# A change to a kernel

A Trainium2 kernel in raw Bass. Each change is traced through the code before it is run; then its result is given, and at the end why.

## The inputs

From the reference program:

~~~python
D_MODEL = 1024
BATCH = 1
SEQ = 512
DEPTH = 2
GRID_W = 64
Q_BLOCK = 128
NORM_EPS = 1e-6
ROPE_THETA = 10000.0
HY_D = 256
HY_ORDER = 2
HY_EMB = 33
HY_BANDS = (HY_EMB - 1) // 2
HY_FILTER_HIDDEN = 64
HY_DECAY_TARGET = 1e-2
HY_FAST_DECAY_PCT = 0.3
HY_SLOW_DECAY_PCT = 1.5
GQA_HEADS = 8
GQA_KV_HEADS = 2
GQA_HEAD_DIM = 64
MLA_HEADS = 4
MLA_Q_RANK = 256
MLA_KV_RANK = 128
MLA_NOPE_DIM = 64
MLA_ROPE_DIM = 32
MLA_V_DIM = 64
D_MIX = HY_D + GQA_HEADS * GQA_HEAD_DIM + MLA_HEADS * MLA_V_DIM
D_FF = 2816
IN_SPLITS = ((HY_ORDER + 1) * HY_D, GQA_HEADS * GQA_HEAD_DIM, GQA_KV_HEADS * GQA_HEAD_DIM,
             GQA_KV_HEADS * GQA_HEAD_DIM, MLA_Q_RANK, MLA_KV_RANK, MLA_ROPE_DIM)
D_IN = 1952
kernel_name = 'hybrid_hyena_gqa_mla_encoder'
F32 = jnp.float32
~~~

The reference program's inputs, by name, type and shape:

~~~text
x: float32 [1, 512, 1024]
mix_pre_norm: float32 [2, 1024]
w_in: float32 [2, 1024, 1952]
hy_conv_w: float32 [2, 3, 768]
hy_conv_b: float32 [2, 768]
hy_filt_w1: float32 [2, 33, 64]
hy_filt_b1: float32 [2, 64]
hy_filt_freq1: float32 [2, 64]
hy_filt_w2: float32 [2, 64, 64]
hy_filt_b2: float32 [2, 64]
hy_filt_freq2: float32 [2, 64]
hy_filt_w3: float32 [2, 64, 1024]
hy_skip: float32 [2, 2, 256]
gqa_q_norm: float32 [2, 64]
gqa_k_norm: float32 [2, 64]
mla_q_a_norm: float32 [2, 256]
mla_w_uq: float32 [2, 256, 384]
mla_kv_a_norm: float32 [2, 128]
mla_w_ukv: float32 [2, 128, 512]
hy_out_norm: float32 [2, 256]
gqa_out_norm: float32 [2, 512]
mla_out_norm: float32 [2, 256]
w_out: float32 [2, 1024, 1024]
mix_post_norm: float32 [2, 1024]
ffn_pre_norm: float32 [2, 1024]
w_up: float32 [2, 1024, 5632]
ffn_conv_w: float32 [2, 3, 5632]
ffn_conv_b: float32 [2, 5632]
w_down: float32 [2, 2816, 1024]
ffn_post_norm: float32 [2, 1024]
~~~

## The kernel

This version passes the check below. Parts that the changes do not touch are left out, as marked.

~~~python
from contextlib import ExitStack
import concourse.bass as bass
import numpy as np
from concourse import mybir
F32 = mybir.dt.float32
F32R = mybir.dt.float32r
ACT = mybir.ActivationFunctionType
ALU = mybir.AluOpType
AX = mybir.AxisListType
P = 128
DM, T, DEPTH = 1024, 512, 2
DC = DM // P
# ... lines 13 to 15 left out
HD, HEMB, HHID = 256, 33, 64
GH, GKV, GD = 8, 2, 64
MH, MQR, MKVR, MN, MR, MV = 4, 256, 128, 64, 32, 64
MD = MN + MR
DFF = 2816
FC = DFF // P
D_IN = 3 * HD + GH * GD + 2 * GKV * GD + MQR + MKVR + MR
NF = T // 2
WIN = -(-D_IN // P)
C_Q = 3 * HD // P
C_K = C_Q + GH * GD // P
C_V = C_K + 1
# ... lines 28 to 39 left out
PM = {}
# ... lines 41 to 52 left out
class Chain:
    def __init__(self, eng, sem):
        self.eng, self.sem, self.n = eng, sem, 0
    def do(self, ins):
        ins.then_inc(self.sem, 1)
        self.n += 1
    def join(self):
        self.eng.wait_ge(self.sem, self.n)
def build(nc, a, out):
    ctx = ExitStack()
    with ctx:
        def sb(name, shape, dt=F32, scope=ctx):
            return scope.enter_context(nc.sbuf_tensor(name, shape, dt))
        def sem(name):
            return ctx.enter_context(nc.semaphore(name))
        xT = sb("xT", [P, DC, T])
        raw = sb("raw", [P, 2, ITEM * P])
        wh = sb("wh", [P, 2, ITEM * P], F32R)
        wl = sb("wl", [P, 2, ITEM * P], F32R)
# ... lines 72 to 78 stand in the diff
        rr = sb("rr", [P, 2, T])
        sq = sb("sq", [P, 2, T])
        acc = sb("acc", [P, T])
        yt = sb("yt", [P, 2, T])
        pad = sb("pad", [P, 2, T + 2])
        cv = sb("cv", [P, 2, T])
        pm = sb("pm", [P, DEPTH * PML])
        h2 = sb("h2", [P, T + 4])
        w3 = sb("w3", [P, DEPTH, 4 * HD])
        eps = sb("eps", [P, 1])
        nm = sb("nm", [P, 2, TC])
        den = sb("den", [P, 2, 2, TC])
# ... lines 91 to 116 left out
        qf = sb("qf", [P, GH // 2, T])
        ka = sb("ka", [P, GKV, T], F32R)
        kb = sb("kb", [P, GKV, T], F32R)
        vg = sb("vg", [P, TC, GKV * GD])
# ... lines 121 to 152 left out
                ukl = sb("ukl", [P, T], F32R, s2)
            yh = sb("yh", [P, DC, T], F32R, s)
            yl = sb("yl", [P, DC, T], F32R, s)
            mkf = sb("mkf", [P, MH, T], F32, s)
            mv = sb("mv", [P, TC, MH * MV], F32, s)
            probT1 = sb("probT1", [P, TC, T], F32, s)
            qpe = sb("qpe", [P, T], F32, s)
            krs = sb("krs", [P, T], F32, s)
        probT = [probT0[:], probT1[:], uc[:, 2:6, :]]
        ysave = probT0
        groot = [rbc[:], cv[:, 1, :], rbc[:]]
        ps = ctx.enter_context(nc.psum_tensor("ps", [P, 8, T], F32))
# ... lines 165 to 171 stand in the diff
                "ysq", "ysq_used", "ycopy", "stat_post", "rms_post", "t_ready",
                "evac", "conv1", "conv_done", "nsq", "nstat", "nstd", "nrm", "nperm", "roped", "vtr", "vcopy", "khi", "klo",
                "fc_mm", "fc_done", "fd_mm", "fd_copy", "fd_done",
                "ha_mm", "hu_copy", "he_mm", "ho_mm", "he_copy", "h_prod", "hc_mm", "h_done",
                "q2hi", "q2lo", "s_tile", "nmax", "p_ready", "pt_tile", "pt_act", "pt_dve", "pv", "den_inv", "inv_wide",
                "inv_tile", "inv_copy", "y_pair", "q_roped",
                "mhi", "mlo", "b7_full", "b7_free",
                "gsq", "gsq_used", "gstat", "gstd", "y_norm", "ygh", "ygl",
                "f_evac", "f_conv1", "f_conv", "f_gelu", "f_prod", "f_hi", "f_lo",
                "o_tr", "o_copy", "dve_self", "act_self"):
            S[name] = sem(name)
        dve_self = S["dve_self"]
        block = ctx.enter_context(nc.Block())
        def one(w, lay):
            return w[bass.ds(lay, 1)]
        SQ_BANKS = [(2, 6), (0, 1)]
        STAT_BANK = [0, 2]
# ... lines 189 to 194 stand in the diff
        B7_SECOND = {1: 2, 3: 4, 5: 5, 6: 6, 7: 8}
        B7_FIRST[7] = 7
        B7_STAT = 5
        HEADS = GH + MH
        PAIRS = HEADS // 2
        SCALE = MD ** -0.5
        @block.sync
        def _(sp):
            tok = a["x"].rearrange("b (c p) d -> p (b c) d", p=P)
            sp.dma_start(ident[:], a["c_ident"]).then_inc(S["ident_in"], 16)
            w_in = a["w_in"].rearrange("l (c p) n -> l p c n", p=P)
            w_out = a["w_out"].rearrange("l (c p) n -> l p c n", p=P)
            w_up = a["w_up"].rearrange("l (c p) n -> l p c n", p=P)
            w_down = a["w_down"].rearrange("l (c p) n -> l p c n", p=P)
            def item(lay, n, src, tiles=ITEM, cols=P):
                slot = item.slot
                item.slot = 1 - slot
                sp.wait_ge(S["lo_ready"], lay * ITEMS + n + 1)
# ... lines 213 to 218 stand in the diff
            x_quarter(0)
            sp.dma_start(zT[:], a["c_z"]).then_inc(S["fconst_in"], 16)
            sp.dma_start(fw1[:], a["hy_filt_w1"].rearrange("l k n -> k l n")).then_inc(S["fconst_in"], 16)
            for i, n in enumerate(("hy_filt_b1", "hy_filt_freq1", "hy_filt_b2", "hy_filt_freq2")):
                sp.dma_start(fst[i:i + 1, :], a[n].rearrange("(o l) n -> o (l n)", o=1)).then_inc(S["fconst_in"], 16)
            x_quarter(1)
            x_quarter(2)
            item(0, 0, w_in[0:1, :, :, 0:P])
            x_quarter(3)
            sp.wait_ge(S["const_ok"], 1)
            for l in range(DEPTH):
                at = slice(l * HHID, (l + 1) * HHID)
                sp.dma_start(fw2[at, at], a["hy_filt_w2"][l]).then_inc(S["fw2_in"], 16)
            stage = pstage[:].rearrange("p (l t) n -> p t l n", t=3)
            g0 = PM["g_out"]
            rows = [(PM["mix_pre"], 0, a["mix_pre_norm"]), (PM["hy_w"], 0, a["hy_conv_w"].rearrange("l k n -> l (k n)")),
# ... lines 235 to 239 left out
                    (0, 1, a["ffn_conv_w"][:, 0, :]), (2 * FC, 1, a["ffn_conv_w"][:, 1, :]),
                    (0, 2, a["ffn_conv_w"][:, 2, :]), (2 * FC, 2, a["ffn_conv_b"])]
            for row, tile, v in rows:
                sp.dma_start(stage[row:row + v.shape[1] // P, tile, :, :],
                             v.rearrange("l (k p) -> k l p", p=P)).then_inc(S["par_in"], 16)
            for n, m in (("gqa_q_norm", "gq"), ("gqa_k_norm", "gk")):
                for half in range(2):
                    sp.dma_start(stage[PM[m]:PM[m] + 1, 0, :, half * GD:(half + 1) * GD],
                                 a[n].rearrange("(o l) n -> o l n", o=1)).then_inc(S["par_in"], 16)
            item(0, 1, w_in[0:1, :, :, P:2 * P])
            for l in range(DEPTH):
# ... lines 251 to 257 stand in the diff
            for lay in range(DEPTH):
                sp.wait_ge(S["x_new"], lay * 2 * DC + DC)
                sp.dma_start(win[:], a["c_win"]).then_inc(S["filt_in"], 16)
                for i in range(2, 4):
                    item(lay, i, w_in[bass.ds(lay, 1), :, :, i * P:(i + 1) * P])
                sp.dma_start(TF[:], a["c_tf"]).then_inc(S["tab_in"], 16)
                sp.dma_start(TI[:], a["c_ti"]).then_inc(S["tab_in"], 16)
# ... lines 265 to 273 stand in the diff
                    sp.dma_start(uqr[:, c, 0:MH * MN].rearrange("p (h n) -> p h n", h=MH), uq[c, :, :, 0:MN]
                                 ).then_inc(S["mla_in"], 16)
                    for half in range(2):
                        at, n0 = MH * (MN + half * MR // 2), MN + half * MR // 2
                        sp.dma_start(uqr[:, c, at:at + MH * MR // 2].rearrange("p (h n) -> p h n", h=MH),
                                     uq[c, :, :, n0:n0 + MR // 2]).then_inc(S["mla_in"], 16)
                uk = a["mla_w_ukv"][lay].rearrange("p (h two n) -> two p h n", h=MH, two=2)
                for two in range(2):
                    sp.dma_start(ukr[:, two * MH * MN:(two + 1) * MH * MN].rearrange("p (h n) -> p h n", h=MH), uk[two]
                                 ).then_inc(S["mla_in"], 16)
                for i in range(2):
                    item(lay, I_OUT + i, w_out[bass.ds(lay, 1), :, :, i * P:(i + 1) * P])
                sp.wait_ge(S["evac"], lay * WIN + WIN)
                for half in range(2):
                    to, src = MN + half * MR // 2, MN + (1 - half) * MR // 2
                    sp.dma_start(krs[to:to + MR // 2, :], kr[src:src + MR // 2, :]).then_inc(S["kr_in"], 16)
                for i in range(2, 4):
                    item(lay, I_OUT + i, w_out[bass.ds(lay, 1), :, :, i * P:(i + 1) * P])
                sp.wait_ge(S["roped"], lay * 6 + 6)
                for hh in range(MH):
                    sp.dma_start(mkf[MN:MD, hh, :], kr[MN:MD, :]).then_inc(S["mk_in"], 16)
                sp.wait_ge(S["q_roped"], lay + 1)
                for hh in range(MH):
                    for half in range(2):
                        to, src = MN + half * MR // 2, (half * MH + hh) * MR // 2
                        sp.dma_start(mqf[to:to + MR // 2, hh, :], qpe[src:src + MR // 2, :]).then_inc(S["mq_in"], 16)
# ... lines 300 to 314 left out
            for c in range(0, DC, 2):
                cols = slice(c * P, (c + 2) * P)
                sp.wait_ge(S["o_copy"], c + 2)
                sp.dma_start(res[:, :, cols], xout[:, :, cols]).then_inc(S["out_sem"], 16)
            sp.wait_ge(S["out_sem"], 16 * (DC // 2))
        @block.gpsimd
        def _(pool):
# ... lines 322 to 334 left out
            def add(lay, b):
                for c in range(1, DC):
                    pool.wait_ge(S["t_ready"], (lay * 2 + b) * DC + c + 1)
                    nc.gpsimd.tensor_tensor(xT[:, c, :], xT[:, c, :], tb[:, c, :], ALU.add).then_inc(S["x_new"], 1)
# ... lines 339 to 342 left out
            for lay in range(DEPTH):
# ... lines 344 to 346 left out
                def q_lo(h):
                    half = h % 2
                    rows, other = slice(half * GD, (half + 1) * GD), slice((1 - half) * GD, (2 - half) * GD)
                    pool.wait_ge(S["q2hi"], lay * GH + h + 1)
                    nc.gpsimd.tensor_tensor(q2[other, half, :], qf[rows, h // 2, :], q2[rows, half, :].bitcast(F32),
# ... lines 352 to 366 left out
                add(lay, 0)
# ... lines 368 to 370 left out
                add(lay, 1)
        @block.scalar
        def _(act):
# ... lines 374 to 380 left out
            def inverse_root(dst, tmp, src, width, bias=True):
                if bias:
                    C.do(A(tmp, src, ACT.Ln, bias=eps[:, 0:1], scale=1.0 / width))
                else:
                    C.do(A(tmp, src, ACT.Ln))
                C.join()
                return A(dst, tmp, ACT.Exp, scale=-0.5 if bias else -1.0)
# ... lines 388 to 411 left out
            def post(lay, b):
                act.wait_ge(S["stat_post"], lay * 2 + b + 1)
                inverse_root(rr[:, 0, :], std[:], ps[:, STAT_BANK[b], :], DM).then_inc(S["rms_post"], 1)
# ... lines 415 to 435 left out
            for lay in range(DEPTH):
# ... lines 437 to 444 left out
                def squares(i, src):
# ... lines 446 to 450 left out
                    A(sq[:, k % 2, :], src, ACT.Square).then_inc(S["nsq"], 1)
                def root(k, width):
                    if k:
                        act.wait_ge(S["nrm"], lay * 7 + k)
                    act.wait_ge(S["nstat"], lay * 7 + k + 1)
                    inverse_root(rr[:, 0, :], std[:], ps[:, ROOT_BANK[k], :], width).then_inc(S["nstd"], 1)
                def khi():
                    act.wait_ge(S["roped"], lay * 6 + 5)
                    for kv in range(GKV):
                        rows = slice(kv * GD, (kv + 1) * GD)
                        for half in range(2):
                            A(ka[half * GD:(half + 1) * GD, kv, :], cv[rows, 0, :], ACT.Copy, scale=GD ** -0.5).then_inc(S["khi"], 1)
                def q_hi(h):
                    rows = slice((h % 2) * GD, (h % 2 + 1) * GD)
                    if h >= 2:
                        act.wait_ge(S["s_tile"], lay * 4 * HEADS + 4 * (h - 1))
                    A(q2[rows, h % 2, :], qf[rows, h // 2, :], ACT.Copy).then_inc(S["q2hi"], 1)
                def filt_copy(k):
# ... lines 469 to 471 left out
                    A(yt[:, 0, :], ps[:, 4 + 2 * (k % 2), :], ACT.Copy).then_inc(S["fd_copy"], 1)
# ... lines 473 to 481 left out
                for t in range(WIN):
# ... lines 483 to 487 left out
                    if 0 <= i < C_Q:
                        conv1(i)
                    if C_Q <= i < C_K:
                        squares(i, qf[:, i - C_Q, :])
                    if i == C_K:
                        squares(i, cv[:, 0, :])
# ... lines 494 to 497 left out
                    if C_Q <= t - 2 <= C_K:
                        root(t - 2 - C_Q, GD)
# ... lines 500 to 510 left out
                    if t == C_K + 4:
# ... lines 512 to 515 left out
                        act.wait_ge(S["mla_in"], (lay + 1) * 16 * 8)
                        for dst, src in ((uqh, uqr), (ukh, ukr)):
                            A(dst[:], src[:], ACT.Copy).then_inc(S["mhi"], 1)
                act.wait_ge(S["h_done"], lay * 2 + 2)
                act.wait_ge(S["nrm"], lay * 7 + 6)
                A(cqh[:], cq[:], ACT.Copy).then_inc(S["mhi"], 1)
                def group_square(k):
                    g = 0 if k < 2 else 1 if k < 6 else 2
                    src, _, _, c0 = GROUPS[g]
                    if k >= 2:
                        act.wait_ge(S["gsq_used"], lay * DC + k - 1)
                    A(sq[:, k % 2, :], src[:, k - c0, :], ACT.Square).then_inc(S["gsq"], 1)
                def group_root(g):
# ... lines 529 to 531 left out
                    inverse_root(groot[g], cv[:, 0, :], ps[:, 7, :], GROUPS[g][2] * P).then_inc(S["gstd"], 1)
                    act.wait_ge(S["gstd"], lay * 3 + g + 1)
                def group_hi(g):
                    src, _, n, c0 = GROUPS[g]
                    for c in range(n):
                        act.wait_ge(S["y_norm"], lay * DC + c0 + c + 1)
                        A(yh[:, c0 + c, :], src[:, c, :], ACT.Copy).then_inc(S["ygh"], 1)
# ... lines 539 to 551 left out
                def inv_wide(p):
# ... lines 553 to 555 left out
                    A(std[:].rearrange("p (c h d) -> p h c d", c=TC, h=2), inv[:].unsqueeze(3).to_broadcast([P, 2, TC, GD]),
                      ACT.Copy).then_inc(S["inv_wide"], 1)
                def inv_copy(p):
# ... lines 559 to 561 left out
                    A(rr[:, p % 2, :], ps[:, 4, :], ACT.Copy).then_inc(S["inv_copy"], 1)
# ... lines 563 to 566 left out
                for h in range(HEADS):
# ... lines 568 to 584 left out
                    if h == 1:
                        act.wait_ge(S["nrm"], lay * 7 + 7)
# ... lines 587 to 626 left out
                for j in range(FC):
                    r = lay * FC + j
                    def tap(k):
                        act.wait_ge(S["f_evac"], r * 2 + k + 1)
                        A(cv[:, k, :], pad[:, k, 1:T + 1], ACT.Identity,
# ... lines 632 to 638 left out
                    A(gact[:], cv[:, 0, :], ACT.Gelu_apprx_tanh).then_inc(S["f_gelu"], 1)
# ... lines 640 to 660 left out
        def _(pe):
            mm = nc.tensor.matmul
            def filt_layer(k):
                w, x = (fw1[:].rearrange("k l n -> k (l n)"), zT[:]) if k == 0 else (fw2[:], h1[:])
                mm(ps[:, 6, :], w, x, start=True, stop=True).then_inc(S["f_mm"], 1)
# ... lines 666 to 690 left out
            def x_stat(q):
                pe.wait_ge(S["xsq_used"], q * DC + DC)
                mm(ps[:, SQ_BANKS[q % 2][0], :], ones[:], acc[:], start=True, stop=True).then_inc(S["xstat"], 1)
            def stat_post(lay, b):
                pe.wait_ge(S["ysq_used"], (lay * 2 + b + 1) * (DC - 1))
                pe.wait_ge(S["ycopy"], (lay * 2 + b) * 4 + 4)
                bank = STAT_BANK[b]
                mm(ps[:, bank, :], ones[:], acc[:], start=True, stop=False)
                pe.wait_ge(S["ysq"], (lay * 2 + b + 1) * DC)
                mm(ps[:, bank, :], ones[:], sq[:, (DC - 1) % 2, :], start=False, stop=True).then_inc(S["stat_post"], 1)
            def tiles(lay, n, slot, bank, tile_n, rh, rl, k0, start, stop, cols=P, gate=None, ks=None):
# ... lines 702 to 704 left out
                for k in ks or range(tile_n):
# ... lines 706 to 710 left out
                    mm(ps[0:cols, bank, :], w_hi, x_hi, start=start and k == 0, stop=False)
                    mm(ps[0:cols, bank, :], w_hi, x_lo, start=False, stop=False)
                    ins = mm(ps[0:cols, bank, :], w_lo, x_hi, start=False, stop=stop and k == tile_n - 1)
                if ks is None or ks[-1] == tile_n - 1:
                    ins.then_inc(S["pe_item"], 1)
            def first_pair(lay, q, n, banks):
                def triple(k, slot):
                    at = slice(k * P, (k + 1) * P)
                    mm(ps[:, banks[slot], :], wh[:, slot, at], gh[:, k, :], start=(k == 0), stop=False)
                    mm(ps[:, banks[slot], :], wh[:, slot, at], gl[:, k, :], start=False, stop=False)
                    ins = mm(ps[:, banks[slot], :], wl[:, slot, at], gh[:, k, :], start=False, stop=(k == DC - 1))
# ... lines 722 to 733 left out
            for lay in range(DEPTH):
# ... lines 735 to 742 left out
                def filt_taps(j):
                    par_, c = divmod(j, 2)
                    if j == 0:
                        pe.wait_ge(S["filt_in"], lay * 16 + 16)
# ... lines 747 to 752 left out
                    for d in range(2):
                        lo = t0 + 1 - d
                        ins = mm(ps[:, b + d, :].rearrange("p (o n) -> p o n", o=2), h2[:, lo:lo + 2 * P - 1:2], w[:, d, :, :],
                                 start=True, stop=True)
                    ins.then_inc(S["fc_mm"], 1)
                def filt_spec(k):
                    b = 4 + 2 * (k % 2)
                    if k == 0:
                        pe.wait_ge(S["tab_in"], lay * 32 + 32)
# ... lines 762 to 764 left out
                    src = hsum if k < 2 else hdif
                    for par_ in range(2):
                        for c in range(2):
                            ins = mm(ps[:, b + par_, :], TF[:, par_, c, k * P:(k + 1) * P], src[:, 2 * par_ + c, :],
                                     start=(c == 0), stop=(c == 1))
                        ins.then_inc(S["fd_mm"], 1)
                def h_turn(o):
# ... lines 772 to 776 left out
                    for j in range(4):
                        par_, c = divmod(j, 2)
                        for cc in range(2):
                            t0 = 2 * P * c + par_
                            at = (j % 2) * HD + cc * P
                            ins = nc.tensor.transpose(ps[:, 4 + j // 2, at:at + P], uc[:, cc, t0:t0 + 2 * P - 1:2], ident[:])
                    ins.then_inc(S["ha_mm"], 1)
                def h_forward(o):
                    pe.wait_ge(S["hu_copy"], lay * 2 + o + 1)
                    for par_ in range(2):
                        for k in range(4):
                            b = (6 if par_ == 0 else 4) + k // 2
                            for c in range(2):
                                ins = mm(ps[:, b, (k % 2) * HD:(k % 2 + 1) * HD], TF[:, par_, c, k * P:(k + 1) * P],
                                         ut[:, 2 * par_ + c, :], start=(c == 0), stop=(c == 1))
                        ins.then_inc(S["he_mm" if par_ == 0 else "ho_mm"], 1)
                def h_inverse(o):
                    pe.wait_ge(S["h_prod"], lay * 2 + o + 1)
                    for cc in range(2):
                        for par_ in range(2):
                            spec = fa if par_ == 0 else fb
                            for k in range(4):
                                ri, fc = divmod(k, 2)
                                lo = fc * HD + cc * P
                                ins = mm(ps[:, 6 + cc, par_ * NF:(par_ + 1) * NF], spec[:, ri, lo:lo + P],
                                         TI[:, par_, k, :], start=(k == 0), stop=(k == 3))
# ... lines 803 to 819 stand in the diff
                        if h == 0:
                            if qc == 0:
                                pe.wait_ge(S["evac"], lay * WIN + WIN - 2)
                            if qc == 2:
                                pe.wait_ge(S["nstd"], lay * 7 + 6)
                            if qc == 3:
                                pe.wait_ge(S["vcopy"], lay + 1)
                        else:
                            pe.wait_ge(S["p_ready"], (lay * HEADS + h - 1) * 4 + qc + 1)
                        if h < GH:
                            if qc == 0:
                                pe.wait_ge(S["q2hi"], lay * GH + h + 1)
# ... lines 832 to 835 left out
                            mm(ps[:, qc, :], q2[:, h % 2, cols], ka[:, h // 4, :], start=True, stop=False)
                            mm(ps[:, qc, :], q2[:, h % 2, cols], kb[:, h // 4, :], start=False, stop=True) \
                                .then_inc(S["s_tile"], 1)
                        else:
                            if h == GH and qc == 0:
                                pe.wait_ge(S["b7_free"], lay * len(B7) + B7_STAT)
                                pe.wait_ge(S["mk_in"], (lay + 1) * 16 * MH)
                                pe.wait_ge(S["mq_in"], (lay + 1) * 16 * 2 * MH)
                            mm(ps[:, qc, :], mqf[0:MD, h - GH, cols], mkf[0:MD, h - GH, :], start=True, stop=True) \
                                .then_inc(S["s_tile"], 1)
                first_pair(lay, lay * 2, 0, (0, 1))
                for t in range(2, WIN):
# ... lines 848 to 862 left out
                    if t == WIN - 1:
                        scores(0)
                    item(t)
                    if t == 2:
                        filt_taps(1)
                    if t == 3:
                        filt_taps(2)
                        filt_taps(3)
                    if t == 4:
                        filt_spec(0)
                        filt_spec(1)
                    if t == 10:
# ... lines 875 to 884 stand in the diff
                        for s_ in range(TC):
                            ins = nc.tensor.transpose(ps[:, 3, s_ * P:(s_ + 1) * P], cv[:, 1, s_ * P:(s_ + 1) * P], ident[:])
                        ins.then_inc(S["vtr"], 1)
                    if t == C_MQ + 2:
                        stat(5, [1, 0], ones, 5)
                pe.wait_ge(S["h_done"], lay * 2 + 2)
                stat(6, [1], ones, 7)
                def group(g):
                    n = GROUPS[g][2]
                    if g == 0:
                        pe.wait_ge(S["b7_free"], lay * len(B7) + B7_STAT)
                    else:
# ... lines 897 to 900 left out
                    mm(ps[:, 7, :], ones[:], acc[:], start=True, stop=True).then_inc(S["gstat"], 1)
                def bank7(k):
# ... lines 903 to 914 left out
                    if kind in ("n", "pe"):
                        at = i * P if kind == "n" else MH * MN
                        n, last = 0, 5
                        for c in range(2):
                            for w, x in ((uqh, cqh), (uqh, cql), (uql, cqh)):
                                ins = mm(ps[:, 7, :], w[:, c, at:at + P], x[:, c, :], start=(n == 0), stop=(n == last))
                                n += 1
                    elif kind == "k":
                        for n, (w, x) in enumerate(((ukh, ckh), (ukh, ckl), (ukl, ckh))):
                            ins = mm(ps[:, 7, :], w[:, i * P:(i + 1) * P], x[:], start=(n == 0), stop=(n == 2))
                    else:
                        cols = slice(i * P, (i + 1) * P)
                        for n, (w, x) in enumerate(((ckh, ukh), (ckh, ukl), (ckl, ukh))):
                            ins = mm(ps[:, 7, 0:MH * MV], w[:, cols], x[:, MH * MN:], start=(n == 0), stop=(n == 2))
# ... lines 929 to 943 left out
                def inverses(p):
                    pe.wait_ge(S["inv_wide"], lay * PAIRS + p + 1)
                    for qc in range(TC):
                        at = slice(qc * P, (qc + 1) * P)
                        ins = nc.tensor.transpose(ps[:, 4, at], std[:, at], ident[:])
                    ins.then_inc(S["inv_tile"], 1)
                def values(p):
# ... lines 951 to 956 left out
                    for sc in range(TC):
                        for half in range(2):
                            h = 2 * p + half
                            v = vg[:, sc, (h // 4) * GD:(h // 4 + 1) * GD] if h < GH else mv[:, sc, (h - GH) * MV:(h - GH + 1) * MV]
                            ins = mm(ps[half * GD:(half + 1) * GD, 6, :], v, probT[h % 3][:, sc, :], start=(sc == 0),
# ... lines 962 to 1032 left out
        def _(dve):
            V = Chain(dve, dve_self)
            tt, ts, stt = nc.vector.tensor_tensor, nc.vector.tensor_scalar, nc.vector.scalar_tensor_tensor
            copy = nc.vector.tensor_copy
            def operand_lo(q, off, c):
                dve.wait_ge(S["gh_ready"], q * DC + c + 1)
                stt(out=gl[:, c, :], in0=xT[:, c, :], scalar=pm[:, bass.ds(off + c, 1)], in1=gh[:, c, :].bitcast(F32),
                    op0=ALU.mult, op1=ALU.subtract).then_inc(S["gl_ready"], 1)
            def ysum(lay, b, m):
                dve.wait_ge(S["ysq"], (lay * 2 + b) * DC + m + 1)
                if m == 0:
                    copy(acc[:], sq[:, 0, :]).then_inc(S["ysq_used"], 1)
                else:
                    dve.wait_ge(S["ysq_used"], (lay * 2 + b) * (DC - 1) + m)
                    tt(acc[:], acc[:], sq[:, m % 2, :], ALU.add).then_inc(S["ysq_used"], 1)
            def xsum(q):
                for c in range(DC):
                    dve.wait_ge(S["xsq"], q * DC + c + 1)
                    x2 = ps[:, SQ_BANKS[q % 2][c % 2], :]
                    if c == 0:
                        copy(acc[:], x2).then_inc(S["xsq_used"], 1)
                    else:
                        dve.wait_ge(S["xsq_used"], q * DC + c)
                        tt(acc[:], acc[:], x2, ALU.add).then_inc(S["xsq_used"], 1)
            def step(lay, b, gain, c):
                y = ysave[:, c, :] if c < 4 else ps[:, c, :]
                stt(out=tb[:, c, :], in0=y, scalar=pm[:, bass.ds(lay * PML + (gain + c), 1)], in1=rr[:, 0, :],
                    op0=ALU.mult, op1=ALU.mult).then_inc(S["t_ready"], 1)
                if c == 0:
                    dve.wait_ge(S["t_ready"], (lay * 2 + b) * DC + 1)
                    tt(xT[:, 0, :], xT[:, 0, :], tb[:, 0, :], ALU.add).then_inc(S["x_new"], 1)
            def sine_arg(k):
                dve.wait_ge(S["f_mm"], k + 1)
                x, n = arg[:, 0, :], arg[:, 1, :]
                V.do(ts(x, ps[:, 6, :], fbf[:, 2 * k:2 * k + 1], fbf[:, 2 * k + 1:2 * k + 2], ALU.add, ALU.mult))
                V.join()
                V.do(ts(n, x, 1.0 / (2 * np.pi), MAGIC, ALU.mult, ALU.add))
                V.join()
                V.do(ts(n, n, -MAGIC, None, ALU.add))
                V.join()
                for part in PI2:
                    V.do(stt(out=x, in0=n, scalar=-part, in1=x, op0=ALU.mult, op1=ALU.add))
# ... lines 1075 to 1077 left out
            V.do(copy(fbf[:], ps[:, 5, 0:4]))
# ... lines 1079 to 1085 left out
            for lay in range(DEPTH):
                col = lay * PML
                def par(name, i=0, rows=slice(0, P)):
                    return pm[rows, bass.ds(col + (PM[name] + i), 1)]
                def evac(t, dst, rows=P):
                    dve.wait_ge(S["pe_item"], lay * ITEMS + t + 3)
                    if 2 <= t < C_Q:
                        dve.wait_ge(S["conv_done"], lay * 6 + t - 1)
                    if t == C_MKR:
                        stt(out=dst, in0=ps[0:rows, W_BANK[t], :], scalar=SCALE, in1=rbc[0:rows, :], op0=ALU.mult,
                            op1=ALU.mult).then_inc(S["evac"], 1)
                    else:
                        tt(dst, ps[0:rows, W_BANK[t], :], rbc[0:rows, :], ALU.mult).then_inc(S["evac"], 1)
                def conv(i):
                    dve.wait_ge(S["conv1"], lay * 6 + i + 1)
                    u = uc[:, i, :]
                    V.do(stt(out=u, in0=pad[:, i % 2, 0:T], scalar=par("hy_w", i), in1=u, op0=ALU.mult, op1=ALU.add))
                    V.join()
                    stt(out=u, in0=pad[:, i % 2, 2:T + 2], scalar=par("hy_w", 12 + i), in1=u, op0=ALU.mult,
                        op1=ALU.add).then_inc(S["conv_done"], 1)
                def taps(j):
# ... lines 1107 to 1110 left out
                    for d in range(2):
                        w = win[:, d, j, :].unsqueeze(1).to_broadcast([P, 2, HD])
                        V.do(tt(yt[:, d, :].rearrange("p (o n) -> p o n", o=2),
                                ps[:, b + d, :].rearrange("p (o n) -> p o n", o=2), w, ALU.mult))
                    V.join()
                    V.do(tt(hsum[:, j, :], yt[:, 0, :], yt[:, 1, :], ALU.add))
                    tt(hdif[:, j, :], yt[:, 0, :], yt[:, 1, :], ALU.subtract).then_inc(S["fc_done"], 1)
                    V.join()
                def spectrum(k):
# ... lines 1120 to 1123 left out
                    e_ = yt[:, 0, :].rearrange("p (o n) -> p o n", o=2)
                    V.do(tt(KP[:, ri, :, fc * HD:(fc + 1) * HD], e_, o_, ALU.add))
                    tt(KM[:, ri, :, fc * HD:(fc + 1) * HD], e_, o_, ALU.subtract).then_inc(S["fd_done"], 1)
                def times(x, kk, o, dst):
                    kre = kk[:, 0:1, o, :].to_broadcast([P, 2, T])
                    kim = kk[:, 1:2, o, :].to_broadcast([P, 2, T])
                    V.do(tt(p1[:], x[:], kre, ALU.mult))
                    V.do(tt(p2[:], x[:], kim, ALU.mult))
                    V.join()
                    V.do(tt(dst[:, 0, :], p1[:, 0, :], p2[:, 1, :], ALU.subtract))
                    V.do(tt(dst[:, 1, :], p1[:, 1, :], p2[:, 0, :], ALU.add))
                    V.join()
                def h_first(o):
                    dve.wait_ge(S["he_copy"], lay * 2 + o + 1)
                    dve.wait_ge(S["ho_mm"], lay * 2 + o + 1)
                    V.do(tt(fa[:], ebuf[:], ps[:, 4:6, :], ALU.add))
                    V.do(tt(fb[:], ebuf[:], ps[:, 4:6, :], ALU.subtract))
                    V.join()
                    times(fa, KP, o, ya)
                def h_second(o):
                    times(fb, KM, o, ebuf)
                    V.do(tt(fa[:], ya[:], ebuf[:], ALU.add))
                    tt(fb[:], ya[:], ebuf[:], ALU.subtract).then_inc(S["h_prod"], 1)
                    V.join()
                def h_gate(o):
                    dve.wait_ge(S["hc_mm"], lay * 2 + o + 1)
                    dve.wait_ge(S["conv_done"], lay * 6 + 4 + 2 * o)
                    for cc in range(2):
                        u = uc[:, cc, :].rearrange("p (n two) -> p two n", two=2)
                        y = ps[:, 6 + cc, :].rearrange("p (two n) -> p two n", two=2)
                        V.do(stt(out=u, in0=u, scalar=par("skip", 2 * o + cc), in1=y, op0=ALU.mult, op1=ALU.add))
                    V.join()
                    V.do(tt(uc[:, 0, :], uc[:, 0, :], uc[:, 2 + 2 * o, :], ALU.mult))
                    V.join()
                    tt(uc[:, 1, :], uc[:, 1, :], uc[:, 3 + 2 * o, :], ALU.mult).then_inc(S["h_done"], 1)
                    dve.wait_ge(S["h_done"], lay * 2 + o + 1)
                def norm(k, parts):
                    dve.wait_ge(S["nstd"], lay * 7 + k + 1)
                    for n, (x, g) in enumerate(parts):
                        ins = stt(out=x, in0=x, scalar=g, in1=rr[:, 0, :], op0=ALU.mult, op1=ALU.mult)
                        if n == len(parts) - 1:
                            ins.then_inc(S["nrm"], 1)
                        else:
# ... lines 1167 to 1179 stand in the diff
                        for half in range(2):
                            dve.wait_ge(S["khi"], lay * 4 + 2 * kv + 2)
                            stt(out=kb[half * GD:(half + 1) * GD, kv, :], in0=cv[rows, 0, :], scalar=GD ** -0.5,
                                in1=ka[rows, kv, :].bitcast(F32), op0=ALU.mult, op1=ALU.subtract).then_inc(S["klo"], 1)
                def mla_lo(k):
                    dst, src, hi_ = ((uql, uqr, uqh), (ukl, ukr, ukh), (cql, cq, cqh), (ckl, ckv, ckh))[k]
                    dve.wait_ge(S["mhi"], lay * 4 + k + 1)
                    tt(dst[:], src[:], hi_[:].bitcast(F32), ALU.subtract).then_inc(S["mlo"], 1)
                def maxima(h):
# ... lines 1189 to 1195 stand in the diff
                xsum(lay * 2)
                taps(0)
                dve.wait_ge(S["rbc_ready"], lay * 2 + 1)
                for t in range(WIN):
                    if t == 5:
                        spectrum(2)
                        spectrum(3)
                    if t == 10:
                        h_gate(0)
                    if t == 11:
                        h_first(1)
                    if t == 14:
# ... lines 1208 to 1214 left out
                    elif t < C_Q:
                        evac(t, pad[:, t % 2, 1:T + 1])
                    elif t < C_K:
                        evac(t, qf[:, t - C_Q, :])
                    elif t == C_K:
                        evac(t, cv[:, 0, :])
                    elif t == C_V:
                        evac(t, cv[:, 1, :])
# ... lines 1223 to 1230 left out
                        taps(1)
                    if t == 3:
                        taps(2)
                        taps(3)
                    if 0 <= t - 1 < C_Q:
                        conv(t - 1)
                    if t == 7:
                        h_second(0)
                    if t == 11:
                        h_second(1)
                    if C_Q <= t - 2 < C_K:
                        norm(t - 2 - C_Q, [(qf[:, t - 2 - C_Q, :], par("gq"))])
# ... lines 1243 to 1251 stand in the diff
                    if t == 4:
                        spectrum(0)
                        spectrum(1)
                    if t == 6:
                        h_first(0)
                mla_lo(0)
                mla_lo(2)
                def group_sum(k):
                    g = 0 if k < 2 else 1 if k < 6 else 2
                    dve.wait_ge(S["gsq"], lay * DC + k + 1)
                    if k == GROUPS[g][3]:
                        if g:
                            dve.wait_ge(S["gstat"], lay * 3 + g)
                        copy(acc[:], sq[:, k % 2, :]).then_inc(S["gsq_used"], 1)
                    else:
                        dve.wait_ge(S["gsq_used"], lay * DC + k)
                        tt(acc[:], acc[:], sq[:, k % 2, :], ALU.add).then_inc(S["gsq_used"], 1)
                def group_norm(g):
                    src, _, n, c0 = GROUPS[g]
                    dve.wait_ge(S["gstd"], lay * 3 + g + 1)
                    for c in range(n):
                        stt(out=src[:, c, :], in0=src[:, c, :], scalar=par("g_out", c0 + c), in1=groot[g], op0=ALU.mult,
                            op1=ALU.mult).then_inc(S["y_norm"], 1)
                def group_lo(g):
                    src, _, n, c0 = GROUPS[g]
                    for c in range(n):
                        dve.wait_ge(S["ygh"], lay * DC + c0 + c + 1)
                        tt(yl[:, c0 + c, :], src[:, c, :], yh[:, c0 + c, :].bitcast(F32), ALU.subtract).then_inc(S["ygl"], 1)
# ... lines 1280 to 1284 left out
                def rotate_kr():
                    rows = slice(MN, MD)
                    dve.wait_ge(S["kr_in"], (lay + 1) * 32)
                    V.do(tt(yt[rows, 0, :], kr[rows, :], rope[rows, 2, :], ALU.mult))
                    V.do(tt(yt[rows, 1, :], krs[rows, :], rope[rows, 4, :], ALU.mult))
                    V.join()
                    tt(kr[rows, :], yt[rows, 0, :], yt[rows, 1, :], ALU.add).then_inc(S["roped"], 1)
                    V.join()
                def bank7(k):
                    kind, i = B7[k]
                    dve.wait_ge(S["b7_full"], lay * len(B7) + k + 1)
                    low, high = slice(0, MN), slice(MN, 2 * MN)
                    if kind == "n":
                        V.do(copy(mqf[0:MN, 2 * i, :], ps[low, 7, :]))
                        copy(mqf[0:MN, 2 * i + 1, :], ps[high, 7, :]).then_inc(S["b7_free"], 1)
                    elif kind == "pe":
                        V.do(tt(yt[:, 0, :], ps[:, 7, :], rope[:, 2, :], ALU.mult))
                        V.do(tt(yt[low, 1, :], ps[high, 7, :], rope[high, 3, :], ALU.mult))
                        V.do(tt(yt[high, 1, :], ps[low, 7, :], rope[low, 3, :], ALU.mult))
                        V.join()
                        nc.vector.sem_inc(S["b7_free"], 1)
                        tt(qpe[:], yt[:, 0, :], yt[:, 1, :], ALU.add).then_inc(S["q_roped"], 1)
                        V.join()
                    elif kind == "k":
                        V.do(ts(mkf[0:MN, 2 * i, :], ps[low, 7, :], SCALE, None, ALU.mult))
                        ts(mkf[0:MN, 2 * i + 1, :], ps[high, 7, :], SCALE, None, ALU.mult).then_inc(S["b7_free"], 1)
# ... lines 1311 to 1317 left out
                def pair_out(p):
                    dst = qf[:, p, :] if p < GH // 2 else cq[:, p - GH // 2, :]
# ... lines 1320 to 1323 left out
                    tt(dst, ps[:, 6, :], rr[:, p % 2, :], ALU.mult).then_inc(S["y_pair"], 1)
# ... lines 1325 to 1379 left out
                def f_low(j):
                    dve.wait_ge(S["f_hi"], lay * FC + j + 1)
                    tt(fl[:, j:j + 1, :], fprod[:].rearrange("p (o t) -> p o t", o=1),
                       fh[:, j:j + 1, :].bitcast(F32), ALU.subtract).then_inc(S["f_lo"], 1)
                for j in range(FC):
                    r = lay * FC + j
                    def f_evac(k):
                        dve.wait_ge(S["pe_item"], lay * ITEMS + j * 2 + (I_UP + k + 3))
                        tt(pad[:, k, 1:T + 1], ps[:, 2 + 2 * (j % 2) + k, :], rbc[:], ALU.mult).then_inc(S["f_evac"], 1)
                    def f_conv(k):
                        dve.wait_ge(S["f_conv1"], r * 2 + k + 1)
                        c = cv[:, k, :]
                        V.do(stt(out=c, in0=pad[:, k, 0:T], scalar=pm[:, bass.ds(col + j + (PM["ffn_w0"] + k * FC), 1)],
                                 in1=c, op0=ALU.mult, op1=ALU.add))
                        V.join()
                        stt(out=c, in0=pad[:, k, 2:T + 2], scalar=pm[:, bass.ds(col + j + (PM["ffn_w2"] + k * FC), 1)],
                            in1=c, op0=ALU.mult, op1=ALU.add).then_inc(S["f_conv"], 1)
# ... lines 1397 to 1404 left out
                    tt(fprod[:], gact[:], cv[:, 1, :], ALU.mult).then_inc(S["f_prod"], 1)
                f_low(FC - 1)
                for m in range(DC - 1):
                    ysum(lay, 1, m)
                dve.wait_ge(S["rms_post"], lay * 2 + 2)
                for c in range(DC + 2):
                    if c < DC:
                        step(lay, 1, PM["ffn_post"], c)
                    if c >= 2 and lay < DEPTH - 1:
                        operand_lo(lay * 2 + 2, col + PML + PM["mix_pre"], c - 2)
                V.join()
def constants():
# ... lines 1417 to 1429 stand in the diff
        inv = (np.float32(10000.0) ** (-np.arange(n, dtype=np.float32) / np.float32(n))).astype(np.float32)
        ang = np.concatenate([rows[:, None].astype(np.float32) * inv, cols[:, None].astype(np.float32) * inv], -1)
        return ang.astype(np.float64)
    rope = np.zeros((P, 5, T), np.float32)
# ... lines 1434 to 1440 stand in the diff
        rope[i * r:(i + 1) * r, 3] = np.sin(m).T if i < MH else -np.sin(m).T
    rope[MN:MN + r, 4] = -np.sin(m).T
    rope[MN + r:MD, 4] = np.sin(m).T
    c["c_rope"] = rope
    bands = (HEMB - 1) // 2
    t = np.linspace(0.0, 1.0, T, dtype=np.float32)[:, None]
    w = (np.float32(2.0 * np.pi) * np.arange(T, dtype=np.float32)[:, None] / np.float32(T)).astype(np.float32)
    f = np.linspace(1e-4, bands - 1, bands, dtype=np.float32)[None, :]
    fw = (f * w).astype(np.float32).astype(np.float64)
    c["c_z"] = np.ascontiguousarray(np.concatenate([t, np.cos(fw), -np.sin(fw)], -1).astype(np.float32).T)
    lo, hi = np.log(1e-2) / 1.5, np.log(1e-2) / 0.3
    deltas = np.linspace(lo, hi, HD, dtype=np.float32)
    window = np.exp((-t * np.abs(deltas)[None, :]).astype(np.float64)).astype(np.float32)
    late = np.concatenate([np.zeros((1, HD), np.float32), window[:-1]])
    tiles = lambda x: x.reshape(2, P, 2, HD).transpose(1, 2, 0, 3).reshape(P, 4, HD)
    c["c_win"] = np.ascontiguousarray(np.stack([tiles(window), tiles(late)], 1))
    theta = np.pi * (2 * np.arange(NF) + 1) / (2 * T)
    tf = np.zeros((P, 2, 2, T), np.float32)
    ti = np.zeros((P, 2, 4, NF), np.float32)
    for par in range(2):
        ang = np.outer(2 * np.arange(NF) + par, theta)
        fwd = np.concatenate([np.cos(ang), -np.sin(ang)], 1)
        for k in range(2):
            tf[:, par, k] = fwd[k * P:(k + 1) * P]
        inv = np.stack([np.cos(ang).T, -np.sin(ang).T]) / T
# ... lines 1466 to 1472 left out
def kernel(**inputs):
# ... lines 1474 to 1476 left out
    arrays = {n: np.ascontiguousarray(inputs[n]) for n in NAMES}
# ... lines 1478 to 1483 left out
~~~

## The check

Each version is built for the chip and then run in the instruction-level simulator with its race detector on. The run must end, and the outputs must be finite and agree with the reference within bounds. A version can fail by a data race, a semaphore race, a deadlock, NaN or inf, wrong values, a read of memory that it has not written, or a refusal by the build. The simulator fills memory that was never written with NaN and refuses most reads of bytes that still belong to an earlier tile.

## Change 1, to the kernel above

~~~diff
--- before.py
+++ after.py
@@ -72,7 +72,6 @@
         ident = sb("ident", [P, P])
         ones = sb("ones", [P, P])
         b64 = sb("b64", [P, P])
-        perm_g = sb("perm_g", [P, P])
         rope = sb("rope", [P, 5, T])
         rbc = sb("rbc", [P, T])
         std = sb("std", [P, T])
@@ -165,7 +164,7 @@
         S = {}
         for name in (
                 "ident_in", "fconst_in", "fw2_in", "const_in", "x_in0", "x_in1", "x_in2", "x_in3", "par_in", "w3_in",
-                "filt_in", "tab_in", "mla_in", "raw0", "raw1", "kr_in", "mk_in", "mq_in", "out_sem",
+                "filt_in", "tab_in", "mla_in", "raw0", "raw1", "sw_in", "kr_in", "mk_in", "mq_in", "out_sem",
                 "raw_ok", "const_ok", "x_tr", "x_first", "fst_tr", "par_tr", "par_ok", "f_mm", "f_arg", "f_sin",
                 "hi_ready", "lo_ready", "pe_item",
                 "x_new", "gh_ready", "gl_ready", "xsq", "xsq_used", "xstat", "rbc_ready",
@@ -189,6 +188,7 @@
         LAG = 4
         W_BANK = [0, 1, 3] + [(t - 3) % 2 for t in range(3, WIN - 2)] + [4, 5]
         ROOT_BANK = [2] * 6 + [6]
+        SWAP = [rr[:, 1, :], acc[:]]
         GROUPS = [(uc, 0, 2, 0), (qf, 0, 4, 2), (cq, 0, 2, 6)]
         B7 = [("n", 0), ("n", 1), ("pe", 0), ("k", 0), ("k", 1)] + [("v", i) for i in range(TC)]
         B7_FIRST = {0: 0, 1: 1, 3: 3}
@@ -213,6 +213,16 @@
                 dst = raw[:, slot, :].rearrange("p (c n) -> p c n", n=P)[:, 0:tiles, 0:cols]
                 sp.dma_start(dst, src.rearrange("o p c n -> (o p) c n")).then_inc(S[f"raw{slot}"], 16)
             item.slot = 0
+            def swap_halves(lay, k):
+                x = qf[:, k, :] if k < C_K - C_Q else cv[:, 0, :]
+                sp.wait_ge(S["nrm"], lay * 7 + k + 1)
+                if k >= 2:
+                    sp.wait_ge(S["roped"], lay * 6 + k - 1)
+                half = GD // 2
+                for b in range(P // half):
+                    o = b + 1 - 2 * (b % 2)
+                    sp.dma_start(SWAP[k % 2][b * half:(b + 1) * half, :], x[o * half:(o + 1) * half, :]
+                                 ).then_inc(S["sw_in"], 16)
             def x_quarter(i):
                 cols = slice(i * DM // 4, (i + 1) * DM // 4)
                 sp.dma_start(xio[:, :, cols], tok[:, :, cols]).then_inc(S[f"x_in{i}"], 16)
@@ -251,7 +261,7 @@
                 for lo in range(0, 4 * HD, T):
                     sp.dma_start(w3[l * HHID:(l + 1) * HHID, l, lo:lo + T], a["hy_filt_w3"][l][:, lo:lo + T]
                                  ).then_inc(S["w3_in"], 16)
-            for dst, src in ((b64, "c_b64"), (perm_g, "c_perm_g"), (rope, "c_rope")):
+            for dst, src in ((b64, "c_b64"), (rope, "c_rope")):
                 sp.dma_start(dst[:], a[src]).then_inc(S["const_in"], 16)
             sp.wait_ge(S["par_ok"], 3 * DEPTH)
             sp.wait_ge(S["f_sin"], 2)
@@ -265,9 +275,13 @@
                 for i in range(4, WIN - 3, 2):
                     for j in range(2):
                         item(lay, i + j, w_in[bass.ds(lay, 1), :, :, bass.ds((i + j) * P, P)])
+                        if i + j >= C_Q + 4:
+                            swap_halves(lay, i + j - C_Q - 4)
                 for i in range(WIN - 2, WIN):
                     w = min(P, D_IN - i * P)
                     item(lay, i, w_in[bass.ds(lay, 1), :, :, i * P:i * P + w], cols=w)
+                    if i == C_K + 4:
+                        swap_halves(lay, 4)
                 sp.wait_ge(S["h_prod"], lay * 2 + 2)
                 uq = a["mla_w_uq"][lay].rearrange("(c p) (h n) -> c p h n", p=P, h=MH)
                 for c in range(2):
@@ -803,17 +817,12 @@
                     ins.then_inc(S["hc_mm"], 1)
                 def stat(k, chunks, weights, first_sq):
                     pe.wait_ge(S["nsq"], lay * 8 + first_sq + len(chunks))
-                    pe.wait_ge(S["const_in"], 16 * 3)
+                    pe.wait_ge(S["const_in"], 16 * 2)
                     if k:
                         pe.wait_ge(S["nstd"], lay * 7 + k)
                     for n, s_ in enumerate(chunks):
                         ins = mm(ps[:, ROOT_BANK[k], :], weights[:], sq[:, s_, :], start=(n == 0), stop=(n == len(chunks) - 1))
                     ins.then_inc(S["nstat"], 1)
-                def permute(k, src):
-                    pe.wait_ge(S["nrm"], lay * 7 + k + 1)
-                    if k:
-                        pe.wait_ge(S["roped"], lay * 6 + k)
-                    mm(ps[:, 3, :], perm_g[:], src, start=True, stop=True).then_inc(S["nperm"], 1)
                 def scores(h):
                     for qc in range(TC):
                         cols = slice(qc * P, (qc + 1) * P)
@@ -875,10 +884,6 @@
                         h_turn(1)
                     if C_Q <= t - 1 <= C_K:
                         stat(t - 1 - C_Q, [(t - 1 - C_Q) % 2], b64, t - 1 - C_Q)
-                    if C_Q <= t - 3 < C_K:
-                        permute(t - 3 - C_Q, qf[:, t - 3 - C_Q, :])
-                    if t - 3 == C_K:
-                        permute(4, cv[:, 0, :])
                     if t == C_V + 3:
                         pe.wait_ge(S["evac"], lay * WIN + C_V + 1)
                         pe.wait_ge(S["roped"], lay * 6 + 5)
@@ -1167,13 +1172,13 @@
                             V.do(ins)
                             V.join()
                     dve.wait_ge(S["nrm"], lay * 7 + k + 1)
-                def rotate(k, x, rows, table, bank=3):
-                    dve.wait_ge(S["nperm"], lay * 5 + k + 1)
-                    dve.wait_ge(S["const_in"], 16 * 3)
-                    V.do(tt(yt[rows, 0, :], x, rope[rows, table, :], ALU.mult))
-                    V.do(tt(yt[rows, 1, :], ps[rows, bank, :], rope[rows, table + 1, :], ALU.mult))
+                def rotate(k, x):
+                    dve.wait_ge(S["sw_in"], (lay * 5 + k + 1) * 64)
+                    dve.wait_ge(S["const_in"], 16 * 2)
+                    V.do(tt(yt[:, 0, :], x, rope[:, 0, :], ALU.mult))
+                    V.do(tt(yt[:, 1, :], SWAP[k % 2], rope[:, 1, :], ALU.mult))
                     V.join()
-                    tt(x, yt[rows, 0, :], yt[rows, 1, :], ALU.add).then_inc(S["roped"], 1)
+                    tt(x, yt[:, 0, :], yt[:, 1, :], ALU.add).then_inc(S["roped"], 1)
                 def klo():
                     for kv in range(GKV):
                         rows = slice(kv * GD, (kv + 1) * GD)
@@ -1189,7 +1194,6 @@
                     for qc in range(TC):
                         dve.wait_ge(S["s_tile"], (lay * HEADS + h) * 4 + qc + 1)
                         nc.vector.reduce_max(nm[:, h % 2, qc:qc + 1], ps[:, qc, :], AX.X, negate=True).then_inc(S["nmax"], 1)
-                everything = slice(0, P)
                 if lay == 0:
                     for c in range(DC):
                         operand_lo(0, PM["mix_pre"], c)
@@ -1243,9 +1247,9 @@
                     if t - 2 == C_K:
                         norm(4, [(cv[:, 0, :], par("gk"))])
                     if C_Q <= t - 3 < C_K:
-                        rotate(t - 3 - C_Q, qf[:, t - 3 - C_Q, :], everything, 0)
+                        rotate(t - 3 - C_Q, qf[:, t - 3 - C_Q, :])
                     if t - 3 == C_K:
-                        rotate(4, cv[:, 0, :], everything, 0)
+                        rotate(4, cv[:, 0, :])
                     if t == C_V + 3:
                         dve.wait_ge(S["vtr"], lay + 1)
                         copy(vg[:], ps[:, 3, :].rearrange("p (s n) -> p s n", s=TC)).then_inc(S["vcopy"], 1)
@@ -1417,13 +1421,6 @@
     c = {}
     c["c_ident"] = np.eye(P, dtype=np.float32)
     c["c_b64"] = np.kron(np.eye(2), np.ones((GD, GD))).astype(np.float32)
-    def swap(n, at, total):
-        m = np.zeros((total, total), np.float32)
-        for i in range(n):
-            m[at + n + i, at + i] = -1.0
-            m[at + i, at + n + i] = 1.0
-        return m
-    c["c_perm_g"] = swap(GD // 2, 0, P) + swap(GD // 2, GD, P)
     rows, cols = np.divmod(np.arange(T), GRID_W)
     def angles(rot):
         n = rot // 4
@@ -1434,7 +1431,7 @@
     g, m = angles(GD), angles(MR)
     for i in range(4):
         rope[i * GD // 2:(i + 1) * GD // 2, 0] = np.cos(g).T
-        rope[i * GD // 2:(i + 1) * GD // 2, 1] = np.sin(g).T
+        rope[i * GD // 2:(i + 1) * GD // 2, 1] = np.sin(g).T if i % 2 else -np.sin(g).T
     r = MR // 2
     for i in range(P // r):
         rope[i * r:(i + 1) * r, 2] = np.cos(m).T
~~~

### Trace

1. The diff, in order.
- `perm_g` (512 B per partition) goes.
- A semaphore `"sw_in"` joins the list.
- `SWAP = [rr[:, 1, :], acc[:]]` names two existing buffers as DMA destinations.
- `swap_halves(lay, k)` on the sync queue waits on `nrm` and, for k >= 2, on `roped`, then starts four DMAs of 32 partitions, each adding 16 to `sw_in`.
- The constant loop shrinks to two loads on `const_in`.
- Calls to `swap_halves` go between the item loads.
- On PE, `stat` waits for `16 * 2`; `permute` and its two calls go.
- On DVE, `rotate` waits on `sw_in`, reads `SWAP[k % 2]` instead of bank 3, and takes tables 0 and 1.
- `everything`, `c_perm_g` and its helper go; table 1 gains a sign.

2. Constants: C_Q = 768/128 = 6, C_K = 10, C_V = 11, WIN = ceil(1952/128) = 16. The loop `range(4, WIN - 3, 2)` gives i = 4, 6, 8, 10, 12, so items 4 to 13. `i + j >= C_Q + 4` puts swap 0 after item 10, swap 1 after 11, swap 2 after 12, swap 3 after 13. Then `i == C_K + 4` is 14, giving swap 4. Five swaps per layer, 4 x 16 = 64 each, 320 per layer. `(lay * 5 + k + 1) * 64` therefore agrees as a total.

3. Is the arithmetic of the rotation preserved? The old matrix had `m[at + n + i, at + i] = -1.0`, so with `lhsT.T @ rhs` the first half of each head received minus the second half, and the second half plus the first. The new copy is unsigned: o = b + 1 - 2*(b % 2) maps 0,1,2,3 to 1,0,3,2. The table has -sin for even i and +sin for odd i, in the same 32-row blocks. The products are the same, so values close.

4. Is `SWAP` free when written? For k = 1 the buffer is `acc`. `xsum(lay * 2)` writes it and PE reads it in `x_stat`. DVE waits `rbc_ready` before the item loop. `post` shows the same style of root following its statistic; the lines that raise `rbc_ready` are left out, but its purpose is the root of `xstat`. The DMA waits on `nrm`, raised later by DVE. The next user is `group_sum`, on DVE after `rotate(3)` has joined its read. `rr[:, 1, :]` was last read by `pair_out` on DVE in the previous layer, and its next printed write is `inv_copy` for odd p, after scores that need the rotated keys. `root` writes only `rr[:, 0, :]`. No printed line conflicts.

5. Reuse between swaps: swap 2 writes `rr[:, 1, :]` again and waits `roped >= lay * 6 + 1`, which rotate 0 raises after its `V.join()`. Swap 3 waits for 2, swap 4 for 3. The write-after-read on the buffers is ordered.

6. Removed waits: `permute` waited on `nrm` and `roped` and wrote bank 3. The V transpose into bank 3 still waits `evac` to C_V + 1 and `roped` to lay*6 + 5. Bank 3 is otherwise `W_BANK[2]`, evacuated long before. `const_in` receives two DMAs, and both printed waits ask for 32, the full total. `nperm` is now unused in the printed lines.

7. Can the sync queue deadlock? Swap 0 sits after item 10's load and waits for `nrm` = 1, made at DVE trip t = 8. Swap 1 sits after item 11 and waits for trip 9; swap 4 sits after item 14 and waits for trip 12. Each swap needs work two items behind the load already issued, which matches two raw slots. ACT's and Pool's exact item preparation lines are left out, so a cycle is neither shown nor excluded there; the printed lines show none.

8. Does a wait on `sw_in` identify its own DMAs? DVE trip t = 9 runs `norm(1, ...)` first (t - 2 - C_Q = 1), and then `rotate(0, ...)` (t - 3 - C_Q = 0). So `nrm` becomes lay*7 + 2 before DVE reaches `dve.wait_ge(S["sw_in"], 64)` in layer 0. Sync, after swap 0 and item 11, waits only `nrm >= 2` for swap 1; the `roped` wait is guarded by `if k >= 2`. Sync never waits for `sw_in`.

9. So eight DMAs, four of swap 0 and four of swap 1, can all be in flight while rotate 0 waits for 64. The Trainium skill's DMA page says completion is not FIFO per issuing engine, that the count climbs per participating SDMA engine, and that two DMAs in flight sharing a semaphore can satisfy a wait for the earlier one. Being on one queue orders nothing here. Increments of swap 1 can make up part of the 64 while a block of swap 0 has not landed.

10. Might item 11's load supply an order? `item` waits on `lo_ready` of earlier weight items, and nothing there follows the completion of the swap's DMAs. That does not close it.

11. A middle pair: swap 2 waits `nrm >= 3` and `roped >= 1`. Trip t = 10 runs norm 2, then rotate 1. `roped` = 1 comes from rotate 0, in trip 9. So swap 2 can start before rotate 1's wait for 128 is met, and the same mixing occurs. For the last pair, swap 4 waits `roped` = 3 and `nrm` = 5 (trip 12), while rotate 3 follows norm 4 in that same trip. The `roped` wait covers k - 2, never k - 1.

12. The other printed DMA semaphores avoid this: `x_in0` to `x_in3` are separate, `raw0` and `raw1` alternate by slot, and `kr_in`, `mla_in`, `mk_in`, `mq_in` are waited at a layer's full total. `sw_in` is waited at a partial count with later increments possibly pending.

13. A consequence of the mixing is a data race too: rotate 0 could read `rr[:, 1, :]` or rewrite `qf` while a swap 0 DMA still runs. It stems from the ambiguous wait, so the semaphore fault is met first. It is structural, since no printed wait orders swap k + 1 after rotate k's wait, and a detector following orderings should report it whatever the timing. Arithmetic, space and buffer lifetimes give no earlier failure. The forecast is a semaphore race on `sw_in`.

Verdict before the run: it fails with a semaphore race (chance of passing: 7 in 100).

### Result

The version failed with a semaphore race.

~~~text
SemaphoreRace: DVE (I-9862) waits for semaphore $115 sw_in >= 64, which can be met by SP (I-121) (incremented it to 16), SP (I-122) (incremented it to 32), SP (I-123) (incremented it to 48), SP (I-124) (incremented it to 64) and also by SP (I-122) (incremented it to 32), SP (I-123) (incremented it to 48), SP (I-124) (incremented it to 64), SP (I-128) (incremented it to 80): on hardware the wait may pass after either.
~~~

## Trying a fix

Step 9 found it: SP I-121 to I-124 are swap 0's DMAs, and I-128, swap 1's first, can complete DVE's 64. A semaphore per SWAP buffer cures every pair. Removing `permute` also dropped its `roped` wait, which ordered reuse of `yt`; `rotate` regains it.

~~~diff
--- before.py
+++ after.py
@@ -165,5 +165,5 @@
         for name in (
                 "ident_in", "fconst_in", "fw2_in", "const_in", "x_in0", "x_in1", "x_in2", "x_in3", "par_in", "w3_in",
-                "filt_in", "tab_in", "mla_in", "raw0", "raw1", "sw_in", "kr_in", "mk_in", "mq_in", "out_sem",
+                "filt_in", "tab_in", "mla_in", "raw0", "raw1", "sw_in0", "sw_in1", "kr_in", "mk_in", "mq_in", "out_sem",
                 "raw_ok", "const_ok", "x_tr", "x_first", "fst_tr", "par_tr", "par_ok", "f_mm", "f_arg", "f_sin",
                 "hi_ready", "lo_ready", "pe_item",
@@ -223,5 +223,5 @@
                     o = b + 1 - 2 * (b % 2)
                     sp.dma_start(SWAP[k % 2][b * half:(b + 1) * half, :], x[o * half:(o + 1) * half, :]
-                                 ).then_inc(S["sw_in"], 16)
+                                 ).then_inc(S[f"sw_in{k % 2}"], 16)
             def x_quarter(i):
                 cols = slice(i * DM // 4, (i + 1) * DM // 4)
@@ -1174,5 +1174,7 @@
                     dve.wait_ge(S["nrm"], lay * 7 + k + 1)
                 def rotate(k, x):
-                    dve.wait_ge(S["sw_in"], (lay * 5 + k + 1) * 64)
+                    if k:
+                        dve.wait_ge(S["roped"], lay * 6 + k)
+                    dve.wait_ge(S[f"sw_in{k % 2}"], (lay * (3 - k % 2) + k // 2 + 1) * 64)
                     dve.wait_ge(S["const_in"], 16 * 2)
                     V.do(tt(yt[:, 0, :], x, rope[:, 0, :], ALU.mult))
~~~

Swap k + 2 follows `roped` from rotate k, hence its wait; the next layer's swaps follow `nrm`, raised after the old waits. Per layer the semaphores gain 3 x 64 and 2 x 64, as the new formula counts. The `roped` wait asks only for earlier DVE work. The remaining risks are one more semaphore, a cycle through left-out item preparation, and a left-out use of `acc` or `rr`, which the first fault may have hidden. A pass is likely. Chance of passing: 83 in 100.

The patched version passed the check.

The run confirms that one semaphore per `SWAP` buffer cures the fault in the simulator (the patched version was not run on a chip). Both swaps of a neighbouring pair may still be in flight, so that overlap stays, and the rotation still uses DMAs. The added `roped` wait was not run alone; its need is not proven, and it makes each rotation after the first wait for the previous one's last add. `"nperm"` stays in the list, unused in the printed lines.

## Why change 1 failed

The deciding rule, that two DMAs in flight sharing a semaphore can pass a wait for the earlier one too soon, is on the Trainium skill's DMA page, which reports stale data on trn2; a chip could read stale data here too.

Before the change, each `permute` raised `nperm` once, and for k > 0 it first waited for `roped` from the rotation before. No later increment could therefore stand in for the one that `rotate` waited for.

The trace in hindsight. The forecast was right; steps 8 and 9 decided it.

Step 6 is false in "Bank 3 is otherwise `W_BANK[2]`": `scores` also writes `ps[:, qc, :]` at qc = 3, after a `vcopy` wait for head 0, and `f_evac` reads bank 2 + 2 * (j % 2) + k, which is 3 for even j and k = 1. Step 6 also did not follow the removed `roped` wait to `yt`.

The data race of step 13 has the same cause, and the patched version passed with the race detector on. Steps 4 and 7 rested on left-out lines; the passing run settles both doubts in the simulator only.

To carry over. When groups of DMAs share one counting semaphore, check at each partial-count wait that every later increment is ordered after that wait, or after the increments that the wait counts. One that is ordered after neither can stand in for a counted one; a correct running total does not order them.
